# A change to a kernel

A Trainium2 kernel in raw Bass. Each change is traced through the code before it is run; then its result is given, and at the end why.

## The inputs

From the reference program:

~~~python
D_MODEL = 1024
BATCH = 1
SEQ = 512
DEPTH = 1
A_WIDTH = 256
A_GROUPS = 4
A_GDIM = A_WIDTH // A_GROUPS
CHUNK = 128
B_WIDTH = 256
POOL_WINDOWS = (2, 4, 8, 16)
B_GROUPS = len(POOL_WINDOWS)
B_GDIM = B_WIDTH // B_GROUPS
C_HEADS = 4
C_HEAD_DIM = 64
C_VDIM = 2 * C_HEAD_DIM
C_QK_WIDTH = C_HEADS * 2 * C_HEAD_DIM
C_V_WIDTH = C_HEADS * C_VDIM
Q_BLOCK = 128
N_BUCKETS = 32
MAX_EXACT = 16
MAX_DISTANCE = 128
IN_COLS = 2 * A_WIDTH + B_WIDTH + 2 * C_QK_WIDTH + C_V_WIDTH
N_BRANCH = 3
D_FF = 2816
CONV_WIDTH = 3
EPS = 1e-6
MEM_LEN = 256
A_HEADS = 8
A_HEAD_DIM = 64
A_WIDTH_2 = A_HEADS * A_HEAD_DIM
MOBA_BLOCK = 256
MOBA_TOPK = 3
G_HEADS = 4
G_WIDTH = D_MODEL - A_WIDTH_2
G_HEAD_V = G_WIDTH // G_HEADS
G_KEY_WIDTH = G_WIDTH // 2
G_HEAD_K = G_KEY_WIDTH // G_HEADS
G_GATE_RANK = 16
G_GATE_NORM = 16.0
G_CHUNK = 64
MIX_WIDTH = A_WIDTH_2 + G_WIDTH
IN_SPLITS = (A_WIDTH_2, A_WIDTH_2, A_WIDTH_2, G_KEY_WIDTH, G_KEY_WIDTH, G_WIDTH, G_GATE_RANK, G_WIDTH)
X_HEADS = 4
def setup_inputs(seed=0):
    out = dict(first_inputs(seed))
    for name, value in second_inputs(seed + 1).items():
        if name != "x":
            out[name + "_2"] = value
    return out
def setup_inputs(seed=0):
    import zlib
    import numpy as np
    out = dict(_drawn_inputs(seed))
    spreads = {}
    factors = {'b_gate': 8.0,
     'sgu_ln_g': 3.821,
     'sgu_ln_b': 8.0,
     'sgu_b': 2.968,
     'diff_lam': 6.582,
     'conv_b': 8.0,
     'b_gate_2': 2.76,
     'g_norm_2': 3.052,
     'norm_xattn_2': 8.0,
     'norm_mem_2': 7.251,
     'norm_mlp_2': 5.9}
    for name, (base, spread) in spreads.items():
        noise = np.random.default_rng([zlib.crc32(name.encode()), seed]).standard_normal(out[name].shape)
        drawn = base * np.exp(spread * noise) if base else spread * noise
        out[name] = jnp.asarray(drawn.astype(out[name].dtype))
    for name, factor in factors.items():
        out[name] = (out[name] * factor).astype(out[name].dtype)
    return out
~~~

## The kernel

This version passes the check below. Parts that the changes do not touch are left out, as marked.

~~~python
import math
import numpy as np
import concourse.bass as bass
from concourse import mybir
F32 = mybir.dt.float32
F32R = mybir.dt.float32r
U32 = mybir.dt.uint32
ALU = mybir.AluOpType
ACT = mybir.ActivationFunctionType
AX_X = mybir.AxisListType.X
P = 128
D = 1024
KT = D // P
T = 512
TT = T // P
# ... lines 16 to 25 left out
HEADS = 12
LINE = 640
# ... lines 28 to 41 left out
M = 256
MT = M // P
FF2 = 4096
CHUNKS2 = FF2 // P // KT
PLAIN2 = 4
PAIRS2 = KT // 2
ITEMS2 = 2 * BLOCKS2 + UNITS2
P1A, Q5A, P1B, Q5B, P6A, P6B, P2A, P2B, P7A, P7B, Q3A, Q3B, R4A, R4B = range(UNITS2)
COMBINATION = (0, 3, 0, 3, 5, 5, 2, 2, 4, 4, 6, 6, 1, 1)
PRODUCT_BANK = (0, 4, 0, 4, 0, 0, 2, 2, 0, 0, 4, 4, 0, 0)
# ... lines 52 to 54 left out
BANK_B, BANK_A, BANK_D = (6, 7), (2, 5), (3, 4)
LATER, SOONER = range(4, 8), range(4)
CHUNK = 128
# ... lines 58 to 65 left out
    at = 0
# ... lines 67 to 74 left out
class Panel:
    def __init__(self, first, step=0, i=0):
        self.first, self.step, self.i = first, step, i
        self.slot = first % RING
        self.index = first + step * i if step else first
        row = first - UNITS1 if first >= P_END1 else first
# ... lines 81 to 86 left out
        self.sem, self.before = sem, before
    def at(self, n):
        return self.before + n
class Up1:
    def __init__(self, v):
        self.index = P_UP + v
# ... lines 93 to 99 left out
        self.bank = 1 - self.half
        self.pair = PLAIN1 // 4 * (c == 0) + i
        self.lap = c + [half_of1(d, n) for d in range(c + 1) for n in range(GROUPS1[d] if d < c else i)].count(self.half)
        self.index = P_UP + sum(ITEMS1[:c]) + PLAIN1 * (c == 0) + BLOCKS2 * i + ORDER1.index(product)
        self.slot = self.index % RING
        self.width = D
# ... lines 106 to 111 left out
        self.index = P_UP + sum(ITEMS1[:c + 1]) - UNITS2 + j
        self.slot = self.index % RING
        self.pairs = range(2 * self.half, min(2 * self.half + 2, TILES1[c] // 2))
        self.width = T * len(self.pairs)
# ... lines 116 to 133 left out
class Up2:
    def __init__(self, u):
        self.index = P_FF2 + u
        self.slot = self.index % RING
        row = P_FF2 - UNITS1 + u
        self.stage, self.round = row % RING, row // RING + 1
class Unit2:
    def __init__(self, c, j):
        self.c, self.j, self.half = c, j, (j // 2) % 2 if j < P6A else j % 2
        self.product, self.lap = BLOCK_OF_UNIT[j], 2 * c + self.half
        self.index = P_FF2 + PLAIN2 - BLOCKS2 + ITEMS2 * c + 2 * BLOCKS2 + j
        self.slot = self.index % RING
# ... lines 146 to 149 left out
        self.index = P_FF2 + PLAIN2 - BLOCKS2 + ITEMS2 * c + BLOCKS2 * g + product
# ... lines 151 to 155 left out
        self.eng, self.sem, self.n, self.per, self.i = eng, sem, 0, 0, 0
# ... lines 157 to 181 left out
    (s.panel_done, s.lo_ready, s.hi_ready, s.evac) = named(
        "panel_done lo_ready hi_ready evac")
# ... lines 184 to 189 left out
    (s.sums, s.col_done, s.mean_ready, s.pow_done) = named(
        "sums col_done mean_ready pow_done")
# ... lines 192 to 217 left out
    (s.out_done, s.x_second, s.sums2, s.act_steps) = named(
        "out_done x_second sums2 act_steps")
# ... lines 220 to 249 left out
    (s.acted2, s.act2_hi, s.act2_ready, s.final_scaled) = named(
        "acted2 act2_hi act2_ready final_scaled")
# ... lines 252 to 260 left out
    sums = 2 * sum(GROUPS1) + 4 * CHUNKS1
# ... lines 262 to 282 left out
    s.taken = Counted(s.ln_pow, 1 + 6 * CHUNKS1)
# ... lines 284 to 290 left out
    s.y_squared = Counted(s.blank_set, 10)
    s.rows_scaled = Counted(s.omean_ready, 1)
    s.weighted = Counted(s.ws_masked, 1)
    return s
def build(nc, dram, out):
    s = semaphores(nc)
    b = place(nc)
    scratch = nc.dram_tensor("bias_lines", (HEADS, P * LINE), F32).ap()
# ... lines 299 to 319 left out
    def at(name, offset, shape, dt=F32):
        return nc.alloc_sbuf_tensor_at(name, [P] + shape, dt, offset=base + int(offset))
# ... lines 322 to 343 left out
    b.sums = nxt("sums", [8])
# ... lines 345 to 449 left out
    b.xch = at("xch", R(0), [PAIRS2, 7, M], F32R)
    b.xcl = at("xcl", R(28), [PAIRS2, 7, M], F32R)
# ... lines 452 to 454 left out
    b.mix = at("mix", R(72), [8, M])
    b.raw = at("raw", R(80), [4, 2, D])
    b.scaled = at("scaled", R(80), [TT, D])
# ... lines 458 to 468 left out
    b.ps = nc.alloc_psum_tensor("ps", [P, 8, 512], F32)
# ... lines 470 to 472 left out
    b.mean = sm[:, 0:4]
    b.rs = sm[:, 4:8]
# ... lines 475 to 490 left out
    b.r2 = b.small2[:, 24:28]
# ... lines 492 to 517 left out
SUM_STAGE = {"S3": 0, "Q3": 1, "S2": 2, "S1": 3}
def xn_block(b, name):
    part, n = {"X21": (0, 0), "X11": (0, 1), "X11T": (0, 1), "X22": (1, 0), "X12": (1, 1),
# ... lines 521 to 525 left out
    sums = {n: b.sums_hi[:, at, :, :] for n, at in SUM_STAGE.items()}
# ... lines 527 to 532 left out
def x_sum_of(b, product):
    part, n = {Q5: (0, 0), P7: (0, 1), P6: (0, 2), Q3: (1, 1)}[product]
# ... lines 535 to 550 left out
    at = VEC[name]
    return b.vec[:, bass.ds(at + k, 1)] if not isinstance(k, int) else b.vec[:, at + k:at + k + 1]
def sync_program(nc, sp, s, b, dram, scratch, out):
# ... lines 554 to 558 left out
    sp.dma_start(b.onehot[0:NB, :], dram["onehot"]).then_inc(s.line_in, 16)
    sp.dma_start(b.tables[0:NB, :], dram["tables"]).then_inc(s.line_in, 16)
    for c in range(1, 4):
        sp.dma_start(b.x[:, 2 * c:2 * c + 2, :], dram["x"][:, 2 * c:2 * c + 2, :]).then_inc(s.x_in[c], 16)
# ... lines 563 to 569 left out
    for t in range(TT):
        sp.dma_start(b.rows[:, t, :], dram["rows"][:, t, :]).then_inc(s.x_in[t], 16)
    sp.dma_start(b.consts[:], dram["consts"]).then_inc(s.consts_in, 16)
# ... lines 573 to 575 left out
    sp.dma_start(b.early[:], dram["early"]).then_inc(s.early_in, 16)
    sp.dma_start(b.ws[:], dram["sgu_w"]).then_inc(s.early_in, 16)
    sp.dma_start(b.inv[:], dram["inv_count"]).then_inc(s.early_in, 16)
    sp.dma_start(b.poolw[:], dram["pool_w"]).then_inc(s.early_in, 16)
# ... lines 580 to 586 left out
    def load_row(row, before):
        sp.wait_ge(s.lo_ready, before + 1)
        sp.dma_start(b.stage[:, row % RING, :], stream[row]).then_inc(s.load[row % RING], 16)
    def base1(p):
        sp.dma_start(b.raw_sum[:, p.half, 0:p.width], weights1(dram, p, 0)).then_inc(s.base_in1[p.half].sem, 16)
    def block1(p, r):
        sp.dma_start(b.raw1[:, r, p.half, 0:p.width], weights1(dram, p, r)).then_inc(s.block_in1[p.half][r].sem, 16)
    for row in range(P_UP // RING * RING, P_UP):
# ... lines 595 to 605 left out
    for c in range(CHUNKS1):
# ... lines 607 to 626 left out
        if c < CHUNKS1 - 1:
# ... lines 628 to 631 left out
            for h in halves:
                sp.wait_ge(s.summed1.sem, s.summed1.at(summed_by1(Unit1(c, R4A + h), R4)))
                base1(next_use1(c, h))
            for r, j in ((1, P7A), (2, Q3A), (3, R4A)):
# ... lines 636 to 642 left out
    for row in range(start + RING, RING * lap):
        load_row(row, row + UNITS1 - RING)
# ... lines 645 to 648 left out
    for row in range(end // RING * RING, end + RING):
        load_row(row, row + UNITS1 - RING)
    def weights(c, h, unit, r):
        return dram["down2"][c, r, :, h, :] if unit else dram["up2"][Block2(c, h, P1).number, r]
    def base(c, h, unit):
        sp.dma_start(b.raw_sum[:, h, :], weights(c, h, unit, 0)).then_inc(s.base_in[h].sem, 16)
    def block(c, h, unit, r):
        sp.dma_start(b.raw[:, r, h, :], weights(c, h, unit, r)).then_inc(s.block_in[h][r].sem, 16)
# ... lines 657 to 667 left out
    for c in range(CHUNKS2):
# ... lines 669 to 676 left out
        if c < CHUNKS2 - 1:
            for h in range(2):
                sp.wait_ge(s.lo_ready, Unit2(c, P1A + 2 * h).index + 1)
                block(c + 1, h, False, 0)
            for h in range(2):
                sp.wait_ge(s.summed.sem, s.summed.at(summed_by(Unit2(c, R4A + h), R4)))
                base(c + 1, h, False)
            for r, j in ((1, P7A), (2, Q3A), (3, R4A)):
# ... lines 685 to 695 stand in the diff
        act.wait_ge(s.vec_in, 16)
        return A(*args, **kw)
    act.dma_start(b.vec[:], dram["vec"]).then_inc(s.vec_in, 16)
    act.dma_start(b.x[:, 0:2, :], dram["x"][:, 0:2, :]).then_inc(s.x_in[0], 16)
    def hi(p):
        act.wait_ge(s.load[p.stage], 16 * p.round)
        if p.first >= RING:
            act.wait_ge(s.panel_done, p.index - RING + 1)
        A(parts_of(b, p)[0], b.stage[:, p.stage, :], ACT.Copy).then_inc(s.hi_ready, 1)
    def x_parts(k, name, evac, sums=None):
# ... lines 706 to 709 left out
        AR(b.hh[:, k, :], b.x[:, k, :], ACT.Copy, scale=col(b, name, k)).then_inc(s.x_hi, 1)
    def x_square(k, half):
        AR(b.tmp[:, half, :], b.x[:, k, :], ACT.Square).then_inc(s.x_squared, 1)
    def row(n):
# ... lines 714 to 716 left out
    AR(b.pick[:, 0:16:5], b.expo[:, 0:4], ACT.Copy, scale=-2.0)
    AR(b.pick[:, 1:16].rearrange("p (h n) -> p h n", n=5)[:, :, 0:4],
       b.expo[:, 0:12].rearrange("p (h n) -> p h n", n=4), ACT.Copy, scale=0.0)
# ... lines 720 to 725 left out
    for k in range(KT):
        if k % 2 == 0:
            act.wait_ge(s.x_in[k // 2], 16)
        x_parts(k, "attn_norm_g", None)
# ... lines 730 to 735 left out
    for t in range(TT):
        act.wait_ge(s.x_in[t], 32)
        A(b.rows[:, t, :], b.rows[:, t, :], ACT.Square, scale=1.0 / 32,
          accum_out=b.sums[:, t:t + 1]).then_inc(s.x_squared, KT // TT)
    hi(Panel(P_U + RING))
    row(1)
# ... lines 742 to 768 left out
    def gate(g, half, dst, evac):
        act.wait_ge(s.evac, evac + 1)
        bias = b.half_bg[:, g:g + 1] if isinstance(g, int) else b.half_bg[:, bass.ds(g, 1)]
        AR(dst, b.tmp[:, half, :], ACT.Tanh, bias=bias, scale=0.5).then_inc(s.gated, 1)
    def exp_pair(qb):
# ... lines 774 to 777 left out
    with act.Fori(0, 4) as i:
        act.dma_start(b.bias[:], bias_tile(scratch, i)).then_inc(s.bias_in, 16)
        act.wait_ge(s.evac, E_K + 4)
        AR(b.qh[:], b.qk[:, i, :], ACT.Copy, scale=0.125).then_inc(s.qk_hi, 1)
        AR(b.kh[:], b.qk[:, 4 + i, :], ACT.Copy).then_inc(s.qk_hi, 1)
        act.wait_ge(s.evac, E_V + 4)
        AR(b.vh[:], b.v[:, :, bass.ds(P * i, P)], ACT.Copy).then_inc(s.v_hi, 1)
# ... lines 785 to 804 left out
    for pair in range(2):
        for h in (2 * pair, 2 * pair + 1):
            act.wait_ge(s.o_evac, h + 1)
            A(b.osq[:, h, :], b.o[:, h, :], ACT.Square).then_inc(s.o_squared, 1)
        for h in (2 * pair, 2 * pair + 1):
            act.wait_ge(s.o_squared, 2 * pair + h + 1)
            AR(b.osqh[:, h, :], b.osq[:, h, :], ACT.Copy).then_inc(s.o_squared, 1)
    for u in range(8):
# ... lines 813 to 821 left out
        if 3 <= u < 7:
            h = u - 3
            act.wait_ge(s.o_normed, h + 1)
            A(b.ych[:, h, :], b.o[:, h, :], ACT.Copy, scale=b.subln).then_inc(s.yc_hi, 1)
    act.wait_ge(s.yab_ready, 4)
    act.wait_ge(s.yc_ready, 4)
    for i in range(2):
        for u in range(4):
            hi(Panel(P_PROJ + u + RING + RING * i))
            act.wait_ge(s.m_summed, 4 * i + u + 1)
            AR(b.mh[:, 4 * i + u, :], b.tmp[:, 0, :], ACT.Copy, scale=0.5).then_inc(s.m_hi, 1)
    def residual_loop(p0, e0, name, norm):
        squares = p0 != P_XO
# ... lines 835 to 853 left out
    def block_hi1(p):
# ... lines 855 to 865 left out
        A(b.wh[:, p.slot, 0:p.width], weight_block1(b, p), ACT.Copy).then_inc(s.hi_ready, 1)
# ... lines 867 to 871 left out
    def singles_hi1(c, m):
        n = FIRST1[c] // 2 + m
        act.wait_ge(s.acted, 2 * n + 2)
        A(b.xch[:, m, 0:3, :], b.mix1[:, 1:4, :], ACT.Copy).then_inc(s.act_hi, 1)
    def sums_hi1(c, m):
        act.wait_ge(s.combined1.sem, s.combined1.at(FIRST1[c] // 2 + m + 1))
        A(b.xch[:, m, 3:7, :], b.mix1[:, 4:8, :], ACT.Copy).then_inc(s.act_hi, 1)
    def tap1(j, a, waits):
        act.wait_ge(s.evac, waits)
        act.wait_ge(s.acted, j - j % 2)
        AR(b.cb[:, a, :], b.gb[:, a, :], ACT.Identity, bias=col(b, "conv_b", j),
           scale=col(b, "conv2", j)).then_inc(s.tapped, 1)
# ... lines 884 to 888 left out
    def block_seed1(p):
# ... lines 890 to 894 left out
        A(b.ps[:, BANK_A[p.bank], :], b.ps[:, BANK_B[p.bank], :], ACT.Copy).then_inc(s.block_copied1.sem, 1)
# ... lines 896 to 907 left out
    def gain_x(k):
        m, j = divmod(k, 2)
        tokens = lambda ap: ap.rearrange("p (h c) -> p h c", h=2)
        AR(b.xn[j][:, 0:2, m, :], tokens(b.x[:, k, :]), ACT.Copy,
           scale=col(b, "ffn_norm_g", k)).then_inc(s.x_gained.sem, 1)
    def xn_hi(name):
        act.wait_ge(s.xn_ready.sem, s.xn_ready.at(XN_READY.index(name) + 1))
        if name in SUM_STAGE:
            last = max(v for v in range(PLAIN1) if Up1(v).stage == SUM_STAGE[name])
            act.wait_ge(s.lo_ready, Up1(last).index + 1)
# ... lines 918 to 953 left out
    for c in range(CHUNKS1):
        for i in range(GROUPS1[c]):
            at = lambda product: Block1(c, i, product)
            own = at(P1)
            last = i == GROUPS1[c] - 1
# ... lines 959 to 981 left out
            if last:
                block_hi1(following[2])
            gelu1(tile1(own, 1), 1)
            if not last:
                block_hi1(following[2])
            if not last or TILES1[c] % 4:
# ... lines 988 to 1003 left out
    def next_hi(k):
        AR(b.hh[:, k, :], b.x[:, k, :], ACT.Copy, scale=b.gg[:, k:k + 1]).then_inc(s.x_hi, 1)
    def next_squares(n, k):
        if n > 4:
            act.wait_ge(s.sums, 18 + n - 2)
        AR(b.sq1[:, n % 4, :] if n else b.sumsq[:], b.x[:, k, :], ACT.Square).then_inc(s.x_squared, 1)
        if n > 4:
            act.wait_ge(s.sums2, n - 2)
        AR(b.sq2[:, n % 4, :] if n else b.sum2[:], b.x[:, k, :], ACT.Square,
           scale=col(b, "final_norm_g", k)).then_inc(s.x_second, 1)
# ... lines 1014 to 1017 left out
        next_hi(k)
    hi(Panel(P_QA + 2))
    for n in (0, 1):
        next_squares(n, LATER[n])
    act.wait_ge(s.taken1.sem, s.taken1.at(6 * CHUNKS1))
    for k in SOONER:
        next_hi(k)
    hi(Panel(P_QA + 3))
# ... lines 1026 to 1032 stand in the diff
def bias_tiles(scratch, h):
    rows = scratch[bass.ds(h, 2), P - 1:P - 1 + (LINE - 1) * P]
    return rows.rearrange("h (p j) -> p h j", p=P)[:, :, 0:T]
def vector_program(nc, dve, s, b):
    V = nc.vector
    st = Steps(dve, s.steps)
    def bank(e):
        return b.ps[:, e % 4, :]
# ... lines 1041 to 1051 left out
    def x_rest(k, name, count):
        dve.wait_ge(s.x_hi, count)
        scale = b.gg[:, bass.ds(k, 1)] if name == "gg" else col(b, name, k)
        V.scalar_tensor_tensor(b.hl[:, k, :], b.x[:, k, :], scale, f32(b.hh[:, k, :]),
                               ALU.mult, ALU.subtract).then_inc(s.h_ready, 1)
    def x_sum(half, count, sums):
        dve.wait_ge(s.x_squared, count)
        dve.wait_ge(s.sums, sums)
        V.tensor_tensor(b.sumsq[:], b.sumsq[:], b.tmp[:, half, :], ALU.add).then_inc(s.sums, 1)
    def mean(n, width=D, eps=1e-6):
        dve.wait_ge(s.col_done, n)
        V.tensor_scalar(b.mean, b.ps[:, 7, 0:4], 1.0 / width, eps, ALU.mult, ALU.add).then_inc(s.mean_ready, 1)
# ... lines 1064 to 1087 left out
    V.tensor_scalar(b.mean, b.sums[:, 0:TT], 1e-6, None, ALU.add).then_inc(s.mean_ready, 1)
# ... lines 1089 to 1094 left out
    dve.wait_ge(s.pow_done, 1)
# ... lines 1096 to 1107 left out
        ins = V.tensor_scalar(b.va[:, t, :], b.ps[:, 2 + t // 2, 256 * (t % 2):256 * (t % 2) + 256],
                              b.rs[:, t:t + 1], None, ALU.mult)
# ... lines 1110 to 1133 left out
    every, high, low = slice(0, P), slice(64, P), slice(0, 64)
# ... lines 1135 to 1173 left out
    for t in range(TT):
# ... lines 1175 to 1178 left out
        V.tensor_scalar(b.v[:, t, :], bank(E_V + t), b.rs[:, t:t + 1], None, ALU.mult).then_inc(s.evac, 1)
# ... lines 1180 to 1291 left out
    def residual_loop(p0, e0, name, norm):
        squares = p0 != P_XO
# ... lines 1294 to 1369 left out
        hi, lo_part = xn_parts(b, name)
# ... lines 1371 to 1387 left out
        n, bank = p.number, p.bank
# ... lines 1389 to 1402 left out
        h, bank = (1, BANK_A[p.bank]) if p.product == P2 else (0, BANK_B[p.bank])
# ... lines 1404 to 1428 left out
        sums = b.ps[:, bank:bank + 2, :].rearrange("p b (n t) -> p (b n) t", n=2)
        V.tensor_tensor(b.x[:, tiles, tokens], b.x[:, tiles, tokens], sums, op).then_inc(s.taken1.sem, 1)
    one, two = slice(M, T), slice(0, M)
    left, right = slice(0, 4), slice(4, 8)
# ... lines 1433 to 1477 left out
    for c in range(CHUNKS1):
# ... lines 1479 to 1485 left out
        for i in range(GROUPS1[c]):
            at = lambda product: Block1(c, i, product)
            own = at(P1)
            last = i == GROUPS1[c] - 1
# ... lines 1490 to 1579 left out
def gpsimd_program(nc, pool, s, b, dram):
    G = nc.gpsimd
    G.memset(b.lines[0:HEADS, T:LINE], NEG).then_inc(s.lines_set, 1)
    def power(n):
        pool.wait_ge(s.mean_ready, n)
        G.tensor_tensor(b.rs, b.mean, b.expo[:, 0:4], ALU.pow).then_inc(s.pow_done, 1)
# ... lines 1586 to 1594 left out
    def add_first1(p):
# ... lines 1596 to 1601 left out
        G.dma_start(b.raw_sum[:, h, 0:p.width], weights1(dram, p, 1), accum_op=ALU.add).then_inc(s.added_in1[h], 16)
    def add_third1(p):
# ... lines 1604 to 1607 left out
        G.dma_start(b.raw1[:, 1, h, 0:p.width], weights1(dram, p, 2), accum_op=ALU.add).then_inc(s.added_in1[h], 16)
# ... lines 1609 to 1623 left out
    pool.wait_ge(s.mean_ready, 3)
    G.tensor_tensor(b.rsa, b.mean, b.expo[:, 0:4], ALU.pow).then_inc(s.pow_a, 1)
    pool.wait_ge(s.mean_b, 1)
    G.tensor_tensor(b.rs, b.mean, b.expo[:, 0:4], ALU.pow).then_inc(s.pow_done, 1)
# ... lines 1628 to 1639 left out
    power(4)
    def weights(c, h, unit, r):
        return dram["down2"][c, r, :, h, :] if unit else dram["up2"][Block2(c, h, P1).number, r]
    def lap_of(c, h, unit):
        return 2 * c + h if unit else 2 * c - 1 + h
    def add_first(c, h, unit):
# ... lines 1646 to 1649 left out
        G.dma_start(b.raw_sum[:, h, :], weights(c, h, unit, 1), accum_op=ALU.add).then_inc(s.added_in[h].sem, 16)
    def add_third(c, h, unit):
        lap = lap_of(c, h, unit)
        pool.wait_ge(s.block_in[h][1].sem, s.block_in[h][1].at(16 * lap + 16))
        pool.wait_ge(s.added_in[h].sem, s.added_in[h].at(32 * lap + 16))
        G.dma_start(b.raw[:, 1, h, :], weights(c, h, unit, 2), accum_op=ALU.add).then_inc(s.added_in[h].sem, 16)
    for c in range(CHUNKS2):
        for h in halves2(c):
            add_first(c, h, False)
        for h in halves2(c):
            add_third(c, h, False)
        for h in range(2):
# ... lines 1662 to 1668 stand in the diff
    def three(out, wh, wl, xh, xl, start, stop):
        MM(out, wh, xh, start=start, stop=False, skip_group_check=True)
        MM(out, wh, xl, start=False, stop=False, skip_group_check=True)
        return MM(out, wl, xh, start=False, stop=stop, skip_group_check=True)
    def begin(p, e):
        pe.wait_ge(s.lo_ready, p.index + 1)
        if e is not None:
            pe.wait_ge(s.evac, e - 3)
# ... lines 1677 to 1679 left out
    def features(p, e, slot, xh=None, xl=None, tiles=range(KT), last=KT, width=T, ready=None, between=None):
        xh, xl = (b.hh, b.hl) if xh is None else (xh, xl)
        begin(p, e)
        for n, k in enumerate(tiles):
# ... lines 1684 to 1688 left out
            ins = three(b.ps[:, slot, 0:width], wh, wl, xh[:, k, 0:width], xl[:, k, 0:width], k == 0, k == last - 1)
# ... lines 1690 to 1708 left out
    def row(n):
        if n == 3:
            pe.wait_ge(s.rs_ready, 1)
        else:
            pe.wait_ge(s.pow_done, n)
        spread(b.ps[:, 7, :], b.rs).then_inc(s.row_done, 1)
    def x_ready(base):
        return lambda k: pe.wait_ge(s.h_ready, base + k + 1)
    def blank(width):
        MM(b.ps[:, 5, 0:width], b.rrow[:, 0:P], b.rrow[:, 0:width], start=True, stop=True)
# ... lines 1719 to 1725 left out
    for part in (range(0, 4), range(4, KT)):
# ... lines 1727 to 1739 left out
    for m in range(2):
# ... lines 1741 to 1744 left out
        for k in range(4 * m, 4 * m + 4):
# ... lines 1746 to 1748 left out
            for t in range(TT):
                tok = slice(P * t, P * t + P)
# ... lines 1751 to 1769 left out
    for g in range(2):
        part = slice(64 * g, 64 * g + 64)
# ... lines 1772 to 1775 left out
    def tokens(first, e0, done, between={}):
        for m in range(4):
            p = Panel(first + m)
            begin(p, None)
            for t in range(TT):
# ... lines 1781 to 1784 left out
                for n in range(2):
                    k = 2 * m + n
                    wh, wl = w(p, 512 * n, 512)
                    tok = slice(P * t, P * t + P)
# ... lines 1789 to 1794 left out
    def score(i, qb):
        if qb >= 2:
            pe.wait_ge(s.scored, 8 * i + 2 * qb - 2)
        width = P * (qb + 1)
        tok = slice(P * qb, P * qb + P)
        for n, (q, k) in enumerate(((b.qh, b.kh), (b.qh, b.kl), (b.ql, b.kh))):
            for c in range(2):
                part = slice(64 * c, 64 * c + 64)
# ... lines 1803 to 1816 left out
    def values(n, pair, bank):
        pe.wait_ge(s.v_ready, pair + 1)
        for kb in range(TT):
            pe.wait_ge(s.turned_ready, 4 * n + kb + 1)
            at, width = turned_offset(kb), (TT - kb) * P
# ... lines 1822 to 1914 left out
        bank = {P2: BANK_A, Q5: BANK_D, Q3: BANK_D}.get(product, BANK_B)[p.bank]
# ... lines 1916 to 1944 left out
    for c in range(CHUNKS1):
# ... lines 1946 to 1982 left out
        unit1(c, Q3A)
        unit1(c, Q3B)
        pe.wait_ge(s.taken1.sem, s.taken1.at(6 * c + 3))
        unit1(c, R4A)
        unit1(c, R4B)
    block2_tensor(nc, pe, s, b, MM, three, begin, w, features, head_sums, turn_heads, column_sums, row, spread, x_ready, tokens, score, turn,
                  values, four_chunks, second_chunks)
# ... lines 1990 to 1996 stand in the diff
    act.wait_ge(s.sums2, 9)
    act.dma_start(b.mem_rows[:], dram["mem_rows"]).then_inc(s.mem_rows_in, 16)
    hi(Panel(P_QA + 2 + RING))
    hi(Panel(P_QA + 3 + RING))
    row(3)
    act.wait_ge(s.rowa_done, 1)
    A(b.rowa[:], b.ps[:, 6, :], ACT.Copy).then_inc(s.rowa_ready, 1)
    for r in range(2):
        act.dma_start(b.wgu[64 * r:64 * r + 64, :], dram["wgu"]).then_inc(s.gate_in.sem, 16)
    act.wait_ge(s.mem_rows_in, 16)
    for t in range(MT):
        A(b.mem_rows[:, t, :], b.mem_rows[:, t, :], ACT.Square, scale=1.0 / 32,
# ... lines 2009 to 2018 left out
    def pair_parts(i):
        act.wait_ge(s.scored, 8 * i + 32)
        act.dma_start(b.bias2[:], bias_tiles(scratch, 4 + 2 * i)).then_inc(s.bias_in, 16)
        act.wait_ge(s.score_done, 8 * i + 32)
        act.wait_ge(s.evac, E_KA + 4)
        AR(b.qh[:], b.qk[:, i, :], ACT.Copy, scale=0.125).then_inc(s.qk_hi, 1)
        AR(b.kh[:], b.qk[:, 4 + i, :], ACT.Copy).then_inc(s.qk_hi, 1)
    def pair_body(i, last):
        def exps(qb):
            act.wait_ge(s.negated, 4 * i + 16 + qb + 1)
            exp_pair(qb)
# ... lines 2030 to 2040 left out
        AR(b.vh[:], b.v[:, :, bass.ds(P * i, P)] if last is False else b.v[:, :, P * i:P * i + P],
# ... lines 2042 to 2051 left out
        AR(b.tmp[:, 0, :], b.rg[:, i, :], ACT.Tanh, scale=0.5).then_inc(s.gated, 1)
# ... lines 2053 to 2065 left out
    act.dma_start(b.masks[:], dram["late"].rearrange("p (l q) -> p l q", q=P)).then_inc(s.late_in.sem, 16)
# ... lines 2067 to 2071 left out
    A(b.la[:], b.la[:], ACT.Exp, scale=-1.0).then_inc(s.act_steps, 1)
# ... lines 2073 to 2080 left out
    A(b.ebl, run[:, CHUNK - 1::CHUNK], ACT.Exp, scale=1.0 / 16).then_inc(s.last_exped, 1)
    hi(Panel(P_VG + 1 + RING))
    act.wait_ge(s.kd_shift, 1)
    A(b.diag[:], b.diag[:], ACT.Exp, scale=1.0 / 16).then_inc(s.kd_exped, 1)
    hi(Panel(P_VG + 2 + RING))
    act.wait_ge(s.rs_ready, 1)
    for t in range(TT):
# ... lines 2088 to 2091 left out
        A(b.vg[:, t, :], b.ps[:, (E_VG + t) % 4, :], ACT.Copy, scale=b.rs[:, t:t + 1]).then_inc(s.evac, 1)
    A(b.qb[:].rearrange("p r t -> p (r t)"), run, ACT.Exp, scale=1.0 / 16).then_inc(s.b_exped, 1)
# ... lines 2094 to 2096 left out
    def memory_values(m):
        hi(Panel(P_XV + m + RING))
        if m % 4 == 3:
            act.wait_ge(s.mpow_done, 1)
            for t in range(MT):
                A(b.vx[:, t, 512 * (m // 4):512 * (m // 4) + 512], b.ps[:, (E_XV + 2 * (m // 4) + t) % 4, :],
                  ACT.Copy, scale=b.mrs[:, t:t + 1]).then_inc(s.evac, 1)
    for n, size in enumerate(LEVELS):
        act.wait_ge(s.shifted, n + 1)
        _, first, second = level_views(b.ee[:, n % 2, :], size)
        A(second, second, ACT.Exp, scale=1.0 / 16).then_inc(s.level_exped, 1)
        A(first, first, ACT.Exp, scale=-1.0 / 16).then_inc(s.level_exped, 1)
# ... lines 2109 to 2112 left out
    for h in range(4):
        act.wait_ge(s.og_done, h + 1)
        A(b.gsq[:, h, :], b.ps[:, 4 + h, :], ACT.Square).then_inc(s.og_squared, 1)
        act.wait_ge(s.og_squared, 2 * h + 1)
        AR(b.gsqh[:, h, :], b.gsq[:, h, :], ACT.Copy).then_inc(s.og_squared, 1)
    act.wait_ge(s.gcol_done, 1)
    A(b.gsum[0:4, :], b.ps[0:4, 4, :], ACT.Copy).then_inc(s.og_squared, 1)
    for h in range(4):
        act.wait_ge(s.og_normed, h + 1)
        A(b.yh2[:, 4 + h, :], b.og[:, h, :], ACT.Copy, scale=b.half_gn).then_inc(s.y_hi, 1)
# ... lines 2123 to 2133 left out
    def xq(j):
# ... lines 2135 to 2137 left out
        A(b.qxh[:, j % 2, :], b.tmp[:, j % 2, :], ACT.Copy, scale=XSCALE).then_inc(s.xq_hi, 1)
# ... lines 2139 to 2193 left out
    def square(u):
# ... lines 2195 to 2200 left out
        A(to, to, ACT.Square).then_inc(s.acted2, 1)
    def singles_hi(m):
        act.wait_ge(s.acted2, 2 * m + 2)
        A(b.xch[:, m, 0:3, :], b.mix[:, 1:4, :], ACT.Copy).then_inc(s.act2_hi, 1)
    def sums_hi(m):
        act.wait_ge(s.combined.sem, s.combined.at(m + 1))
        A(b.xch[:, m, 3:7, :], b.mix[:, 4:8, :], ACT.Copy).then_inc(s.act2_hi, 1)
# ... lines 2208 to 2216 left out
    def scale_x(k):
        m, j = divmod(k, 2)
        tokens = lambda ap: ap.rearrange("p (h c) -> p h c", h=2)
        AR(b.xn[j][:, 0:2, m, :], tokens(b.x[:, k, :]), ACT.Copy,
           scale=col(b, "norm_mlp", k)).then_inc(s.x_scaled.sem, 1)
# ... lines 2222 to 2226 left out
    def seed(c):
        act.wait_ge(s.panel_done, Unit2(c, P1B).index + 1)
        if c:
            act.wait_ge(s.taken.sem, s.taken.at(6 * c))
# ... lines 2231 to 2234 left out
    def block_seed(p):
        act.wait_ge(s.panel_done, p.index + 1)
        if p.c:
            act.wait_ge(s.taken.sem, s.taken.at(6 * (p.c - 1) + 4 + p.half))
        A(b.ps[:, BANK_A[p.half], :], b.ps[:, BANK_B[p.half], :], ACT.Copy).then_inc(s.block_copied.sem, 1)
# ... lines 2240 to 2244 left out
    def block_square(n, quarter, at):
        A(b.block[:, at, :, :], b.block[:, at, :, :], ACT.Square).then_inc(s.acted2, 1)
# ... lines 2247 to 2264 left out
    def block_sums_hi(p, first):
        act.wait_ge(s.combined.sem, s.combined.at(PLAIN2 // 2 + 2 * p.number + 1 + first))
        sums = x_quarters((b.spare1, b.spare2)[first][:])[:, :, 0, 0, :].rearrange("p (b n) c -> p n b c", n=2)
        A(b.xch[:, 2 * p.half:2 * p.half + 2, 3 + first:7:2, :], sums, ACT.Copy).then_inc(s.act2_hi, 1)
# ... lines 2269 to 2291 left out
    for c in range(CHUNKS2):
        for g in halves2(c):
# ... lines 2294 to 2309 left out
            block_copy(at(P6), BANK_B[g], 1)
# ... lines 2311 to 2313 left out
            following = [Block2(c, 1, n) for n in range(RING)] if g == 0 else [Unit2(c, j) for j in range(RING)]
# ... lines 2315 to 2320 left out
            rectify_bank(at(R4), BANK_B[g], 0, 2)
# ... lines 2322 to 2325 left out
        block_hi(Unit2(c, P6A))
# ... lines 2327 to 2330 left out
        block_hi(Unit2(c, P6B))
        block_sums_hi(Block2(c, 1, R4), 1)
        if c == CHUNKS2 - 1:
            act.dma_start(b.grow[:], dram["grow"]).then_inc(s.grow_in.sem, 16)
        for j in range(P2A, UNITS2):
            block_hi(Unit2(c, j))
        if c < CHUNKS2 - 1:
            for product in range(RING):
                block_hi(Block2(c + 1, 0, product))
    def y_square(n, t, part, to):
# ... lines 2341 to 2350 stand in the diff
    act.wait_ge(s.taken.sem, s.taken.at(last + 4))
    for t in range(TT):
        y_square(t, t, right if t < 2 else left, t)
    act.wait_ge(s.taken.sem, s.taken.at(last + 5))
    for t in (2, 3):
        y_square(2 + t, t, right, 4 + t)
    act.wait_ge(s.taken.sem, s.taken.at(last + 6))
# ... lines 2358 to 2369 stand in the diff
        return b.ps[:, e % 4, :]
    def evac_tokens(first, e0, base, dst, beside=()):
        for u in range(3):
            dve.wait_ge(s.panel_done, first + u + 1)
            lo(Panel(first + u + RING))
            if beside:
                beside[u]()
        for t in range(TT):
            if t < TT - 1:
                dve.wait_ge(s.v_done, base + t + 1)
            else:
                dve.wait_ge(s.panel_done, first + 4)
            V.tensor_scalar(dst[:, t, :], bank(e0 + t), b.rs[:, t:t + 1], None, ALU.mult).then_inc(s.evac, 1)
    lo(Panel(P_QA + RING))
    lo(Panel(P_QA + 1 + RING))
    mean(3)
# ... lines 2386 to 2389 left out
    st.link(V.tensor_tensor(b.mean, b.rsa, b.sq_a, ALU.mult))
    st.link(V.tensor_tensor(b.mean, b.mean, b.rsa, ALU.mult))
    V.tensor_scalar(b.mean, b.mean, 1e-6, None, ALU.add).then_inc(s.mean_b, 1)
    dve.wait_ge(s.pow_done, 3)
    V.tensor_tensor(b.rs, b.rs, b.rsa, ALU.mult).then_inc(s.rs_ready, 1)
# ... lines 2395 to 2420 left out
    def pair_body(i, last):
# ... lines 2422 to 2435 left out
        def out(c):
            dve.wait_ge(s.pv_done, 2 * i + 4 + c + 1)
            part = slice(64 * c, 64 * c + 64)
            V.tensor_copy(b.oa[part, i, :], b.ps[part, 7 if c else 4, :]).then_inc(s.o_evac, 1)
# ... lines 2440 to 2744 left out
    def block_singles_rest(p):
        dve.wait_ge(s.act2_hi, PLAIN2 + 3 * p.number + 1)
        V.tensor_tensor(b.xcl[:, pairs_of(p), 0:3, :], by_pair(b.block[:, 1:4, :, :]),
                        f32(b.xch[:, pairs_of(p), 0:3, :]), ALU.subtract).then_inc(s.act2_ready, 1)
# ... lines 2749 to 2761 left out
    def block_sums_rest(p, first):
        dve.wait_ge(s.combined.sem, s.combined.at(PLAIN2 // 2 + 2 * p.number + 1 + first))
        dve.wait_ge(s.act2_hi, PLAIN2 + 3 * p.number + 2 + first)
        sums = (sums1, sums2)[first].rearrange("p (b n) c -> p n b c", n=2)
        V.tensor_tensor(b.xcl[:, pairs_of(p), 3 + first:7:2, :], sums, f32(b.xch[:, pairs_of(p), 3 + first:7:2, :]),
                        ALU.subtract).then_inc(s.act2_ready, 1)
    def combine(m):
# ... lines 2769 to 2773 left out
        V.tensor_tensor(b.mix[:, 7, :], b.mix[:, 3, :], b.mix[:, 6, :], ALU.add).then_inc(s.combined.sem, 1)
# ... lines 2775 to 2783 left out
    def token_norm():
        dve.wait_ge(s.x_squared, 32 + TT)
        V.tensor_scalar(b.mean, b.sums[:, 0:TT], 1e-6, None, ALU.add).then_inc(s.mean_ready, 1)
        dve.wait_ge(s.mean_ready, 5)
        st.link(V.reciprocal(b.r2, b.mean))
        st.link(V.tensor_scalar(b.nr2, b.r2, -1.0, None, ALU.mult))
    def scaled_add(t, columns, bank, factor):
        return V.scalar_tensor_tensor(b.y[:, t, columns], b.ps[:, bank, :], factor[:, t:t + 1], b.y[:, t, columns],
                                      ALU.mult, ALU.add)
    def take(c, n, j, tiles, columns, bank, factor):
        dve.wait_ge(s.panel_done, Unit2(c, j).index + 1)
        dve.wait_ge(s.taken.sem, s.taken.at(6 * c + n - 1))
        scaled_add(tiles.start, columns, bank, factor)
        scaled_add(tiles.start + 1, columns, bank + 1, factor).then_inc(s.taken.sem, 1)
    early, late = slice(2, 4), slice(0, 2)
    left, right = slice(0, T), slice(T, D)
# ... lines 2800 to 2816 left out
    for c in range(CHUNKS2):
# ... lines 2818 to 2849 left out
        last = Block2(c, 1, R4)
        block_sums(last, 0)
        block_singles_rest(last)
        block_sums_rest(last, 0)
        block_lo(Unit2(c, Q5B))
        second_sum(Unit2(c, Q5B))
        block_lo(Unit2(c, P6A))
        block_sums(last, 1)
        block_lo(Unit2(c, P6B))
        if c == 0:
            token_norm()
        block_lo(Unit2(c, P2A))
        block_sums_rest(last, 1)
        fourth_sum(Unit2(c, R4A))
        block_lo(Unit2(c, P2B))
        fourth_sum(Unit2(c, R4B))
        block_lo(Unit2(c, P7A))
        if c == 0:
            dve.wait_ge(s.x_copied.sem, s.x_copied.at(TT))
        take(c, 1, P6B, early, right, 0, b.nr2)
        block_lo(Unit2(c, P7B))
        take(c, 2, Q5B, late, right, 4, b.r2)
        block_lo(Unit2(c, Q3A))
        block_lo(Unit2(c, Q3B))
        block_lo(Unit2(c, R4A))
        take(c, 3, P7B, late, right, 0, b.nr2)
        block_lo(Unit2(c, R4B))
        take(c, 4, P2B, early, left, 2, b.r2)
    def weigh(tiles, columns):
        n = columns.stop - columns.start
# ... lines 2880 to 2898 stand in the diff
    dve.wait_ge(s.taken.sem, s.taken.at(last + 4))
    weigh(early, left).then_inc(s.weighted.sem, 1)
    take(c, 5, Q3B, early, right, 4, b.r2)
    dve.wait_ge(s.taken.sem, s.taken.at(last + 5))
    weigh(early, right).then_inc(s.weighted.sem, 1)
# ... lines 2904 to 2915 stand in the diff
        row(3)
        pe.wait_ge(s.pow_a, 1)
        spread(b.ps[:, 6, :], b.rsa).then_inc(s.rowa_done, 1)
    def memory_row():
        pe.wait_ge(s.mpow_done, 1)
        spread(b.ps[:, 5, 0:M], b.mrs, MT).then_inc(s.mrow_done, 1)
    def second_columns():
        pe.wait_ge(s.sums2, 9)
# ... lines 2924 to 2928 left out
    for half in (LATER, SOONER):
        for u in range(2):
# ... lines 2931 to 2933 left out
            for k in half:
# ... lines 2935 to 2937 left out
                ins = three(b.ps[:, (E_QA + u) % 4, :], wh, wl, b.hh[:, k, :], b.hl[:, k, :], k == LATER[0],
# ... lines 2939 to 2989 left out
    def logits():
# ... lines 2991 to 2994 left out
        for r in range(2):
            part = slice(64 * r, 64 * r + 64)
# ... lines 2997 to 3002 left out
    for h in range(4):
        part = slice(64 * (h % 2), 64 * (h % 2) + 64)
        MM(b.ps[:, 4 + h, :], b.ones[part, :], b.tmp[part, h // 2, :], start=True, stop=True).then_inc(s.level_done, 1)
    def xv(m):
# ... lines 3007 to 3009 left out
        for t in range(MT):
# ... lines 3011 to 3013 left out
            for n in range(2):
                k = 2 * (m % 4) + n
                wh, wl = w(p, 512 * n, 512)
                tok = slice(P * t, P * t + P)
# ... lines 3018 to 3035 left out
    for level in range(1, len(LEVELS) + 1):
# ... lines 3037 to 3041 left out
        if LEVELS[level - 1] == 1:
            for r in range(2):
                for a in range(2):
                    part = slice(64 * a, 64 * a + 64)
# ... lines 3046 to 3050 left out
        for c in range(2 * TT):
            for a in range(2):
                part = slice(64 * a, 64 * a + 64)
# ... lines 3054 to 3060 left out
    def from_states(r):
        for c in range(1, NC):
            tok = slice(CHUNK * c, CHUNK * c + CHUNK)
            for a in range(2):
                part = slice(64 * a, 64 * a + 64)
                MM(b.ps[:, 4 + 2 * r + a, tok], b.states[part, r, c, :], b.qb[part, r, tok], start=c == 1,
                   stop=False, skip_group_check=True)
    def within(h):
        for t in range(TT):
            tok = slice(P * t, P * t + P)
# ... lines 3071 to 3090 left out
    def mix(u, ks, first, last):
# ... lines 3092 to 3127 left out
    def xscores(h):
# ... lines 3129 to 3132 left out
        for qb in range(TT):
            tok = slice(P * qb, P * qb + P)
# ... lines 3135 to 3174 left out
    def up(u, turned=None):
# ... lines 3176 to 3178 left out
        for k in range(KT):
# ... lines 3180 to 3183 left out
            ins = three(b.ps[:, (E_FF2 + u) % 4, :], b.wh[:, p.slot, P * k:P * k + P], b.wl[:, p.slot, P * k:P * k + P],
# ... lines 3185 to 3193 left out
    xh, xl, sh, sl = (x_quarters(part[:]) for part in (b.hh, b.hl, b.xsh, b.xsl))
# ... lines 3195 to 3198 left out
    def block(c, g, product, opens=False):
        p = Block2(c, g, product)
        pe.wait_ge(s.lo_ready, p.index + 1)
        bank = {P2: BANK_A, Q5: BANK_D, Q3: BANK_D}.get(product, BANK_B)[g]
        if c == 0 and product in X_SUMS:
            pe.wait_ge(s.xs_ready.sem, s.xs_ready.at(X_SUMS.index(product) + 1))
        for m in range(PAIRS2):
            high, low = x_block(product, m)
            for n in range(2):
                at = M * m + P * n
# ... lines 3209 to 3219 stand in the diff
        pe.wait_ge(s.lo_ready, p.index + 1)
        if (c or p.half) and p.product in (P1, Q5, P7):
            pe.wait_ge(s.act2_ready, PLAIN2 + 3 * (2 * c + p.half - 1) + {P1: 1, Q5: 2, P7: 3}[p.product])
        for m in (2 * p.half, 2 * p.half + 1):
            if c == 0 and p.half == 0 and j < P6A:
                pe.wait_ge(s.act2_ready, 2 * m + 1 + j % 2)
            for t in range(2):
                ins = part(p, m, t, opens and m == 0, m == PAIRS2 - 1)
        ins.then_inc(s.panel_done, 1)
    for c in range(CHUNKS2):
# ... lines 3230 to 3237 left out
        for g in halves2(c):
# ... lines 3239 to 3245 left out
            if c:
                pe.wait_ge(s.taken.sem, s.taken.at(6 * (c - 1) + 4 + g))
# ... lines 3248 to 3256 left out
        if c:
            pe.wait_ge(s.taken.sem, s.taken.at(6 * c))
# ... lines 3259 to 3271 left out
        pe.wait_ge(s.taken.sem, s.taken.at(6 * c + 1))
        unit(c, P7A)
        unit(c, P7B)
        pe.wait_ge(s.taken.sem, s.taken.at(6 * c + 2))
        unit(c, Q3A)
        unit(c, Q3B)
        pe.wait_ge(s.taken.sem, s.taken.at(6 * c + 3))
        if c < CHUNKS2 - 1:
# ... lines 3280 to 3288 stand in the diff
def chunk_panels(w):
    k, n = w.shape
    return w.reshape(k // P, P, n // P, P).transpose(2, 1, 0, 3).reshape(n // P, P, -1)
def row_panels(w):
    k, n = w.shape
    return w.reshape(k * n // (P * D), D // n, P, n).transpose(0, 2, 1, 3).reshape(-1, P, D)
def quarters1(w):
    w = w.reshape(-1, 2, P, 2, T).transpose(1, 3, 2, 0, 4)
    out = np.zeros((CHUNKS1, 4, P, 2 * D), w.dtype)
    for c, (first, n) in enumerate(zip(FIRST1, TILES1)):
        part = w[:, :, :, first // 2:(first + n) // 2].reshape(2, 2, P, -1)
        for r, (j, half) in enumerate(((0, 0), (0, 1), (1, 1), (1, 0))):
            out[c, r, :, 0:part.shape[3]] = part[j, half]
# ... lines 3302 to 3307 left out
def quarters(w):
    w = w.reshape(CHUNKS2, PAIRS2, 2, P, 2, T).transpose(2, 4, 0, 3, 1, 5).reshape(2, 2, CHUNKS2, P, 2, D)
    return np.stack([w[0, 0], w[0, 1], w[1, 1], w[1, 0]], 1)
def blocks2(w):
    w = w.reshape(KT // 2, 2, P, CHUNKS2, 2, 2, 2, P).transpose(3, 4, 1, 6, 2, 0, 5, 7)
    w = w.reshape(2 * CHUNKS2, 2, 2, P, D)[1:]
# ... lines 3314 to 3379 left out
def kernel(**inputs):
# ... lines 3381 to 3384 left out
    dram = {k[:-5]: nc.dram_tensor(k, v.shape, mybir.dt.from_np(v.dtype), kind="ExternalInput").ap()
# ... lines 3386 to 3390 left out
~~~

## The check

Each version is built for the chip and then run in the instruction-level simulator with its race detector on. The run must end, and the outputs must be finite and agree with the reference within bounds. A version can fail by a data race, a semaphore race, a deadlock, NaN or inf, wrong values, a read of memory that it has not written, or a refusal by the build. The simulator fills memory that was never written with NaN and refuses most reads of bytes that still belong to an earlier tile.

## Change 1, to the kernel above

~~~diff
--- before.py
+++ after.py
@@ -685,11 +685,13 @@
                 for h in range(2):
                     sp.wait_ge(s.lo_ready, Unit2(c, j + h).index + 1)
                     block(c + 1, h, False, r)
-    for t, sem, count in ((2, s.final_scaled, 1), (3, s.rows_scaled.sem, s.rows_scaled.at(1)),
-                          (0, s.rows_scaled.sem, s.rows_scaled.at(2)), (1, s.final_scaled, 2)):
+    every, right = slice(0, D), slice(T, D)
+    for t, columns, sem, count in ((2, every, s.final_scaled, 1), (3, every, s.rows_scaled.sem, s.rows_scaled.at(1)),
+                                   (0, every, s.rows_scaled.sem, s.rows_scaled.at(2)),
+                                   (1, right, s.final_scaled, 2)):
         sp.wait_ge(sem, count)
-        sp.dma_start(out[P * t:P * t + P, :], b.scaled[:, t, :]).then_inc(s.out_done, 16)
-    sp.wait_ge(s.out_done, 16 * TT)
+        sp.dma_start(out[P * t:P * t + P, columns], b.scaled[:, t, columns]).then_inc(s.out_done, 16)
+    sp.wait_ge(s.out_done, 16 * (TT + 1))
 def scalar_program(nc, act, s, b, dram, scratch, line_dram, out):
     A = nc.scalar.activation
     def AR(*args, **kw):
@@ -1026,7 +1028,7 @@
     for n, k in enumerate((*LATER, *SOONER)):
         if n >= 2:
             next_squares(n, k)
-    block2_scalar(nc, act, s, b, dram, scratch, A, AR, hi, row, x_parts, x_square, residual_loop, exp_pair)
+    block2_scalar(nc, act, s, b, dram, scratch, out, A, AR, hi, row, x_parts, x_square, residual_loop, exp_pair)
 def bias_tile(scratch, h):
     row = scratch[h, P - 1:P - 1 + (LINE - 1) * P]
     return row.rearrange("(p j) -> p j", p=P)[:, 0:T]
@@ -1662,7 +1664,7 @@
             add_first(c, h, True)
             add_third(c, h, True)
     for n, part in enumerate((slice(2, 4), slice(0, 1), slice(1, 2))):
-        pool.wait_ge(s.mean_ready, 6 + n)
+        pool.wait_ge(s.mean_ready, 6 + n + n // 2)
         G.tensor_tensor(b.rs[:, part], b.mean[:, part], b.expo[:, part], ALU.pow).then_inc(s.pow_done, 1)
 def tensor_program(nc, pe, s, b):
     MM = nc.tensor.matmul
@@ -1990,7 +1992,7 @@
 def level_views(ap, size):
     v = ap.rearrange("p (n w) -> p n w", w=2 * size)
     return v, v[:, :, 0:size], v[:, :, size:2 * size]
-def block2_scalar(nc, act, s, b, dram, scratch, A, AR, hi, row, x_parts, x_square, residual_loop, exp_pair):
+def block2_scalar(nc, act, s, b, dram, scratch, out, A, AR, hi, row, x_parts, x_square, residual_loop, exp_pair):
     hi(Panel(P_QA + RING))
     act.dma_start(b.mem[:], dram["mem"]).then_inc(s.mem_in, 16)
     hi(Panel(P_QA + 1 + RING))
@@ -2341,10 +2343,12 @@
         at = 2 * (n % 4)
         if n >= 4:
             act.wait_ge(s.y_squared.sem, s.y_squared.at(n - 3))
-        A(b.mix[:, at:at + 2, :], b.y[:, t, part].rearrange("p (h c) -> p h c", c=M), ACT.Square, scale=1.0 / 32,
+        squares = b.mix[:, at:at + 2, :] if part.stop - part.start == T else b.mix[:, at:at + 1, :]
+        A(squares, b.y[:, t, part].rearrange("p (h c) -> p h c", c=M), ACT.Square, scale=1.0 / 32,
           accum_out=b.sums[:, to:to + 1]).then_inc(s.y_squared.sem, 1)
-    def row_scale(t):
-        A(b.scaled[:, t, :], b.scaled[:, t, :], ACT.Copy, scale=b.rs[:, t:t + 1]).then_inc(s.rows_scaled.sem, 1)
+    def row_scale(t, columns):
+        A(b.scaled[:, t, columns], b.scaled[:, t, columns], ACT.Copy,
+          scale=b.rs[:, t:t + 1]).then_inc(s.rows_scaled.sem, 1)
     left, right = slice(0, T), slice(T, D)
     last = 6 * (CHUNKS2 - 1)
     act.wait_ge(s.act2_ready, PLAIN2 + 3 * (2 * CHUNKS2 - 1))
@@ -2358,12 +2362,19 @@
     y_square(6, 0, left, 4)
     act.wait_ge(s.pow_done, 5)
     act.wait_ge(s.weighted.sem, s.weighted.at(3))
-    row_scale(3)
+    row_scale(3, slice(0, D))
     act.wait_ge(s.taken.sem, s.taken.at(last + 7))
-    y_square(7, 1, left, 5)
+    y_square(7, 1, slice(0, M), 5)
+    act.wait_ge(s.taken.sem, s.taken.at(last + 8))
+    y_square(8, 1, slice(M, T), 6)
     act.wait_ge(s.pow_done, 6)
     act.wait_ge(s.weighted.sem, s.weighted.at(4))
-    row_scale(0)
+    row_scale(0, slice(0, D))
+    act.wait_ge(s.pow_done, 7)
+    act.wait_ge(s.weighted.sem, s.weighted.at(6))
+    row_scale(1, left)
+    act.wait_ge(s.rows_scaled.sem, s.rows_scaled.at(3))
+    act.dma_start(out[P:2 * P, left], b.scaled[:, 1, left]).then_inc(s.out_done, 16)
 def block2_vector(nc, dve, s, b, st, lo, evac_row, mean, x_rest, x_sum, residual_loop, score_pair):
     V = nc.vector
     def bank(e):
@@ -2880,19 +2891,20 @@
         return V.tensor_tensor(b.scaled[:, tiles, columns], b.y[:, tiles, columns],
                                b.grow[:, columns].unsqueeze(1).to_broadcast([P, tiles.stop - tiles.start, n]), ALU.mult)
     c, last = CHUNKS2 - 1, 6 * (CHUNKS2 - 1)
-    def last_take(t):
-        dve.wait_ge(s.panel_done, Unit2(c, R4A + t).index + 1)
-        scaled_add(t, left, t, b.r2).then_inc(s.taken.sem, 1)
-        dve.wait_ge(s.taken.sem, s.taken.at(last + 6 + t))
-        weigh(slice(t, t + 1), left).then_inc(s.weighted.sem, 1)
+    def last_take(n, t, columns):
+        dve.wait_ge(s.panel_done, Unit2(c, R4A).index + 1 + n)
+        V.scalar_tensor_tensor(b.y[:, t, columns], b.ps[:, t, columns], b.r2[:, t:t + 1], b.y[:, t, columns],
+                               ALU.mult, ALU.add).then_inc(s.taken.sem, 1)
+        dve.wait_ge(s.taken.sem, s.taken.at(last + 6 + n))
+        weigh(slice(t, t + 1), columns).then_inc(s.weighted.sem, 1)
     def row_mean(t):
         dve.wait_ge(s.y_squared.sem, s.y_squared.at(7 + t))
         V.tensor_scalar(b.mean[:, t:t + 1], b.sums[:, t:t + 1], b.sums[:, 4 + t:5 + t], 1e-6, ALU.add,
                         ALU.add).then_inc(s.mean_ready, 1)
-    def row_scale(t, power, weights):
+    def row_scale(t, columns, power, weights):
         dve.wait_ge(s.pow_done, power)
         dve.wait_ge(s.weighted.sem, s.weighted.at(weights))
-        V.tensor_scalar(b.scaled[:, t, :], b.scaled[:, t, :], b.rs[:, t:t + 1], None,
+        V.tensor_scalar(b.scaled[:, t, columns], b.scaled[:, t, columns], b.rs[:, t:t + 1], None,
                         ALU.mult).then_inc(s.final_scaled, 1)
     dve.wait_ge(s.grow_in.sem, s.grow_in.at(16))
     weigh(late, right).then_inc(s.weighted.sem, 1)
@@ -2904,12 +2916,16 @@
     dve.wait_ge(s.y_squared.sem, s.y_squared.at(6))
     V.scalar_tensor_tensor(b.mean[:, early], b.sums[:, early], 1e-6, b.sums[:, 6:8], ALU.add,
                            ALU.add).then_inc(s.mean_ready, 1)
-    last_take(0)
-    row_scale(2, 5, 3)
+    last_take(0, 0, left)
+    row_scale(2, slice(0, D), 5, 3)
     row_mean(0)
-    last_take(1)
+    last_take(1, 1, slice(0, M))
     row_mean(1)
-    row_scale(1, 7, 5)
+    last_take(2, 1, slice(M, T))
+    dve.wait_ge(s.mean_ready, 8)
+    dve.wait_ge(s.y_squared.sem, s.y_squared.at(9))
+    V.tensor_tensor(b.mean[:, 1:2], b.mean[:, 1:2], b.sums[:, 6:7], ALU.add).then_inc(s.mean_ready, 1)
+    row_scale(1, right, 7, 2)
 def block2_tensor(nc, pe, s, b, MM, three, begin, w, features, head_sums, turn_heads, column_sums, row, spread, x_ready, tokens, score, turn,
                   values, four_chunks, second_chunks):
     def norm_rows():
@@ -3209,11 +3225,11 @@
                 ins = three(b.ps[:, bank, M * n:M * n + M], b.wh[:, p.slot, at:at + P], b.wl[:, p.slot, at:at + P],
                             high, low, opens and m == 0 and n == 0, m == PAIRS2 - 1)
         ins.then_inc(s.panel_done, 1)
-    def part(p, m, t, first, last):
+    def part(p, m, t, first, last, start=0, width=T):
         j = p.j
         tok = slice(P * t, P * t + P)
-        columns = slice(T * (m % 2), T * (m % 2) + T)
-        return three(b.ps[:, PRODUCT_BANK[j] + t, :], b.xch[:, m, COMBINATION[j], tok], b.xcl[:, m, COMBINATION[j], tok],
+        columns = slice(T * (m % 2) + start, T * (m % 2) + start + width)
+        return three(b.ps[:, PRODUCT_BANK[j] + t, start:start + width], b.xch[:, m, COMBINATION[j], tok], b.xcl[:, m, COMBINATION[j], tok],
                      b.wh[:, p.slot, columns], b.wl[:, p.slot, columns], first, last)
     def unit(c, j, opens=False):
         p = Unit2(c, j)
@@ -3280,9 +3296,9 @@
             unit(c, R4A)
             unit(c, R4B)
     pe.wait_ge(s.lo_ready, Unit2(CHUNKS2 - 1, R4B).index + 1)
-    for t in range(2):
+    for t, start, width in ((0, 0, T), (1, 0, M), (1, M, M)):
         for m in range(PAIRS2):
-            ins = part(Unit2(CHUNKS2 - 1, R4A + m // 2), m, t, False, m == PAIRS2 - 1)
+            ins = part(Unit2(CHUNKS2 - 1, R4A + m // 2), m, t, False, m == PAIRS2 - 1, start, width)
         ins.then_inc(s.panel_done, 1)
 def tiles(w):
     return w.reshape(-1, P, w.shape[1])
~~~

### Trace

**Step 1. Hunks in order.**
- Sync tail: the row-1 store shrinks to columns 512:1024. The final wait becomes `16 * (TT + 1)`.
- `block2_scalar` call and definition: a new `out` argument.
- Pool: `mean_ready` waits become `6 + n + n // 2`.
- `y_square`: a one-slot view of `b.mix` for 256-wide parts. `row_scale` takes columns.
- Scalar tail: squares 7 and 8, a left-half scale of row 1, a store from the ACT queue.
- Vector: `last_take(n, t, columns)`, `row_scale` with columns, a third take, an extra add into `b.mean[:, 1:2]`.
- Tensor: `part` gains `start, width`. The last loop makes three groups: bank 0 whole, bank 1 columns 0:256, bank 1 columns 256:512.

**Step 2. Do the output increments add up?** SP issues four stores for t = 2, 3, 0, 1, and ACT issues one. Five times 16 is 80, and `sp.wait_ge(s.out_done, 16 * (TT + 1))` waits for 80. No intermediate value of this shared semaphore is used here, so mixed partial increments cannot satisfy it early. The two row-1 stores write disjoint columns, `right` = 512:1024 and `left` = 0:512. `out` is already a parameter of `scalar_program`, and the call and the definition place it alike.

**Step 3. Pool and `mean_ready`.** `token_norm` waits for 5 and the early mean makes 6. `row_mean(0)` makes 7, `row_mean(1)` makes 8, and the new `tensor_tensor` makes 9. Pool waits 6 + 0 + 0 = 6, 6 + 1 + 0 = 7, 6 + 2 + 1 = 9. `pow_done` then reaches 5, 6, 7, which are the values waited for. The new add reads `b.mean[:, 1:2]` behind `dve.wait_ge(s.mean_ready, 8)`, so the same-engine read-after-write hazard is covered. While Pool reads column 0 at value 7, DVE writes column 1.

**Step 4. Squares and sums.** The counts from n = 0 on are: n = 0..3 write `to` 0..3, n = 4, 5 write 6 and 7, n = 6 writes 4, n = 7 writes 5, n = 8 writes 6.
- Does n = 8 destroy `sums[:, 6]` before the early mean reads it? That read raises `mean_ready` to 6, Pool then raises `pow_done` to 5, and ACT has passed `act.wait_ge(s.pow_done, 5)` before n = 7. The overwrite is ordered.
- `b.mix` slots: n = 7 uses `at` = 6 and view 6:7; n = 8 uses `at` = 0 and view 0:1. The n = 4 user of slot 0 is finished by `s.y_squared.at(5)`. Both sides have shape [128, 1, 256].
- `row_mean(1)` waits at(8), which is n = 7, and adds sums 1 and 5 plus 1e-6. The new add waits at(9) and takes sum 6. Right half, first quarter and second quarter are each counted once, and epsilon once.

**Step 5. Takes and weights.** `taken` goes from last+5 to +6, +7, +8 with n = 0, 1, 2. Each `weigh` waits for its own value, and `y_square(7)` and `y_square(8)` wait for +7 and +8. `weighted` counts: late right 1, early left 2, early right 3, then 4, 5, 6. Row 1 left waits 6, which covers both quarters. Row 1 right waits 2, and its data came with 1. The new `scalar_tensor_tensor` has one tensor input in PSUM (`b.ps`) and one in SBUF (`b.y`), which is legal.

**Step 6. Can the waits form a cycle?** DVE runs take 0, scale row 2, `row_mean(0)` (needs n = 6), take 1, `row_mean(1)` (needs n = 7), take 2, then waits for n = 8. ACT runs n = 6, row 3, n = 7 after +7, n = 8 after +8, then waits for `pow_done` 6 and 7. Pool has 7 after `row_mean(0)` and 9 after n = 8. PE waits for none of these in its last groups. Every wait has an earlier supplier, so no deadlock appears. `rows_scaled` gets 1, 2, 3, and ACT's own store waits for 3.

**Step 7. Tensor operands.** For m = 0..3, the columns of group (1, 256, 256) are 768 − 512 + 0 = 256:512 for even m and 768:1024 for odd m, inside the panel's 1024. The output is `b.ps[:, 1, 256:512]`, of the same width. `first` is False throughout, so no group clears the bank's bits, and the accumulation continues over the earlier products. The three `panel_done` increments match index + 1, + 2, + 3 in `last_take`. The values are right.

**Step 8. What orders DVE's read of bank 1 against PE's third group?** The old loop put t = 0 wholly in bank 0 and t = 1 wholly in bank 1, and each bank was read after its own `panel_done`. In the new loop, group two ends with `ins.then_inc(s.panel_done, 1)`. PE goes straight to group three, twelve matmuls into `b.ps[:, 1, 256:512]`, with no wait between.

The second increment releases `dve.wait_ge(s.panel_done, Unit2(c, R4A).index + 1 + n)` with n = 1, after which DVE reads `b.ps[:, 1, 0:256]`. Both touch bank 1 in all 128 partitions and all four quadrants. The columns are disjoint, but the Trainium skill's page on PSUM says that a collision is decided per bank and quadrant, not by address. A TensorE write beside a VectorE read raises an error even at disjoint columns.

**Step 9. Could another wait close that gap?** Before take 1, DVE passes `pow_done` 5, `weighted` 3 and `y_squared` at(7). All of these derive from take 0 or earlier, so at most from group one. None depends on the third `panel_done`, and PE never waits for `taken` last+7.

A rough timing also allows the overlap. After group one, DVE has a 512-wide PSUM take, a 512-wide weigh, a 1024-wide scale and a small mean, about two microseconds. PE has 24 matmuls of 256 columns, which at full clock and one column per cycle take about two and a half. Take 1 can land in group three's tail. Only the third take, at n = 2, waits for the last write.

**Step 10. Weighing.** Counters, shapes, sums and the split stores agree, and no deadlock or wrong value shows. The one fault is the unordered use of PSUM bank 1: PE's writes to columns 256:512 beside DVE's read of columns 0:256. If the detector judged PSUM by bytes alone, the version would pass. With bank conflicts counted, a data race is the forecast.

Verdict before the run: it fails with a data race (chance of passing: 30 in 100).

### Result

The version failed with a data race.

~~~text
PsumBankConflict: PSUM bank conflict (core 0): DVE READ(ps) and the earlier PE WRITE(ps) both use PSUM bank 1, partitions 0-31, and nothing orders them: the earlier instruction is PE instruction #8418 and engine DVE is only synchronized with PE instructions through #8406.
Prior Instruction I-15197 :  PE Matmult out=[dt.float32@ps_set+768:[[4096, 128], [1, 256]]] in=[dt.float32r@wh_53_set+768:[[4096, 128], [1, 256]], dt.float32r@xcl_172_set+5760:[[7168, 128], [1, 128]]] start_tensor_calc=False stop_tensor_calc=True tile_size=(128, 128) tile_position=(0, 0)  update:S[panel_done]++1
Current Instruction I-6380 : DVE TensorScalarPtr wait:S[panel_done]>=345 out=[dt.float32@y_173_set+1024:[[4096, 128], [1, 256]]] in=[dt.float32@ps_set+512:[[4096, 128], [1, 256]], dt.float32@small2_69_set+25:[[64, 128], [1, 1]], dt.float32@y_173_set+1024:[[4096, 128], [1, 256]]] op0=AluOpType.mult reverse0=False op1=AluOpType.add reverse1=False apply_transpose=False is_tensor_scalar_addr=False is_scalar_tensor_tensor=True is_tensor_tensor_scan=False negate_second_output=False  update:S[ln_pow_taken]++1
~~~

## Trying a fix

Step 8 found it: the prior Matmult, PE #8418, writes `ps_set+768` (group three); the current DVE read at `ps_set+512`, released by `panel_done` 345, is the take with n = 1. PE must wait for that take's `taken` value before reusing bank 1; the three groups stay.

~~~diff
--- before.py
+++ after.py
@@ -3298,4 +3298,6 @@
     pe.wait_ge(s.lo_ready, Unit2(CHUNKS2 - 1, R4B).index + 1)
     for t, start, width in ((0, 0, T), (1, 0, M), (1, M, M)):
+        if start:
+            pe.wait_ge(s.taken.sem, s.taken.at(6 * (CHUNKS2 - 1) + 7))
         for m in range(PAIRS2):
             ins = part(Unit2(CHUNKS2 - 1, R4A + m // 2), m, t, False, m == PAIRS2 - 1, start, width)
~~~

The n = 1 take raises `taken` to last + 7 on completion, so group three starts after the bank 1 read, and the third take still waits for group three. No cycle forms: the second take needs groups one and two, ACT's square n = 6 and Pool's `pow_done` 5, and none of these waits for group three. The increment to last + 8 follows PE's wait. The remaining risk is a fault in the split stores or the `mean_ready` counts that the conflict hid, which the recount does not show. Chance of passing: 88 in 100.

The patched version passed the check.

The run confirms that the conflict is gone and that no second fault stood behind it; the patched version was not run on a chip. The patch cures the fault. All three groups, both quarter takes and the split stores stay, but group three can no longer overlap the work that DVE does up to the n = 1 take. Letting that take wait for the third `panel_done` would also order the bank, at the price of the early read.

## Why change 1 failed

The rule comes from the message and the Trainium skill's page on PSUM: accesses by two engines are kept apart by bank and quadrant, not by address. Before the change, bank 1 held one group in the last loop and was read after that group's increment, with no later PE write beside the read.

A chip would be harmed wherever the accesses overlap: the page gives `PSUM_COLLISION`, status 1004 and mostly wrong read data.

The trace in hindsight. Steps 8 and 9 decided it, and both hold: the two groups share bank 1, and no wait orders group three against the n = 1 take. The counts were recounted: five stores make 80; `mean_ready` reaches 6, 7 and 9 at Pool's waits; `weighted` ends at 6; squares are n = 0 to 8. The pass of the patched version, which leaves all of these alone, agrees with them. Step 9's timing is an estimate that no run shows, and the ordering argument does not need it. Step 10's doubt whether the detector counts bank conflicts is settled: it does. The trace named no second fault, and the patched version showed none.

To carry over. When a PSUM accumulation group is split by columns so that its first part can be read earlier, check that a wait orders that read against every later TensorE write to the same bank and quadrant, in one direction or the other; disjoint columns do not separate them.
